# A change to a kernel

A Trainium2 kernel in Tile. Each change is traced through the code before it is run; then its result is given, and at the end why.

## The inputs

From the reference program:

~~~python
D_MODEL = 1024
BATCH = 1
SEQ = 256
DEPTH = 1
DEC_BATCH = 8
DEC_SEQ = 4
PAST_LEN = 1024
PAGE_SIZE = 128
CONV_DIM = 1024
CONV_WIDTH = 3
HEAD_DIM = 64
N_SLOTS = 8
GROUPS = ((128, 1), (512, 4), (2048, 16))
N_GROUPS = 3
ATTN_DIM = N_GROUPS * N_SLOTS * HEAD_DIM
ATTN_OUT = N_SLOTS * HEAD_DIM
Q_BLOCK = 128
PROJ_COLS = 3 * CONV_DIM + 3 * ATTN_DIM + 2 * D_MODEL
PEER_HEADS = 8
PEER_NKEYS = 128
PEER_EXPERTS = PEER_NKEYS * PEER_NKEYS
PEER_QDIM = 256
PEER_HALF = PEER_QDIM // 2
PEER_TOPK = 16
PEER_CHUNK = 256
EPS = 1e-6
kernel_name = 'hybrid_conv_dilated_attn_peer_step'
_drawn_inputs = setup_inputs
def setup_inputs(seed: int = 0) -> dict:
    key = jax.random.key(seed)
    ks = jax.random.split(key, 20)
    def nrm(k, shape, scale):
        return jax.random.normal(k, shape, jnp.float32) * scale
    def kvbuf(k, win):
        return nrm(k, (DEPTH, DEC_BATCH, min(win, PAST_LEN), 2, N_SLOTS, HEAD_DIM), 1.0)
    return {
        'x_prompt': nrm(ks[0], (BATCH, SEQ, D_MODEL), 1.0),
        'x_sample': nrm(ks[1], (DEC_BATCH, DEC_SEQ, D_MODEL), 1.0),
        'cache_kv_w128': kvbuf(ks[2], GROUPS[0][0]),
        'cache_kv_w512': kvbuf(ks[3], GROUPS[1][0]),
        'cache_kv_w2048': kvbuf(ks[4], GROUPS[2][0]),
        'state_conv': nrm(ks[5], (DEPTH, DEC_BATCH, CONV_WIDTH - 1, CONV_DIM), 1.0),
        'norm1_g': 1.0 + nrm(ks[6], (DEPTH, D_MODEL), 0.02),
        'w_in': nrm(ks[7], (DEPTH, D_MODEL, PROJ_COLS), D_MODEL ** -0.5),
        'conv_w': nrm(ks[8], (DEPTH, CONV_WIDTH, CONV_DIM), CONV_WIDTH ** -0.5),
        'w_out_a': nrm(ks[9], (DEPTH, CONV_DIM, D_MODEL), CONV_DIM ** -0.5),
        'w_out_b': nrm(ks[10], (DEPTH, ATTN_OUT, D_MODEL), ATTN_OUT ** -0.5),
        'w_o': nrm(ks[11], (DEPTH, D_MODEL, D_MODEL), D_MODEL ** -0.5),
        'norm2_g': 1.0 + nrm(ks[12], (DEPTH, D_MODEL), 0.02),
        'peer_wq': nrm(ks[13], (DEPTH, D_MODEL, PEER_HEADS * PEER_QDIM), D_MODEL ** -0.5),
        'peer_keys': nrm(ks[14], (DEPTH, 2, PEER_HEADS, PEER_NKEYS, PEER_HALF), PEER_HALF ** -0.5),
        'peer_u': nrm(ks[15], (DEPTH, PEER_EXPERTS, D_MODEL), D_MODEL ** -0.5),
        'peer_v': nrm(ks[16], (DEPTH, PEER_EXPERTS, D_MODEL), 0.3),
        'final_g': 1.0 + nrm(ks[17], (D_MODEL,), 0.02),
    }
def setup_inputs(seed=0):
    import zlib
    import numpy as np
    out = dict(_drawn_inputs(seed))
    spreads = {}
    factors = {'norm2_g': 2.813, 'final_g': 2.85}
    for name, (base, spread) in spreads.items():
        noise = np.random.default_rng([zlib.crc32(name.encode()), seed]).standard_normal(out[name].shape)
        drawn = base * np.exp(spread * noise) if base else spread * noise
        out[name] = __import__('jax').numpy.asarray(drawn.astype(out[name].dtype))
    for name, factor in factors.items():
        out[name] = (out[name] * factor).astype(out[name].dtype)
    return out
~~~

## The kernel

This version passes the check below. Parts that the changes do not touch are left out, as marked.

~~~python
from contextlib import ExitStack
import numpy as np
import concourse.bass as bass
import concourse.tile as tile
from concourse import bacc as _bacc
from concourse import mybir
from concourse.bass_utils import run_bass_kernel_spmd
F32 = mybir.dt.float32
F32R = mybir.dt.float32r
F16 = mybir.dt.float16
I32 = mybir.dt.int32
U32 = mybir.dt.uint32
AF = mybir.ActivationFunctionType
OP = mybir.AluOpType
AX = mybir.AxisListType
P = 128
D = 1024
NT = 288
NP = 256
NS = 32
KT = 8
SLOTS = 8
HD = 64
GROUPS = ((128, 1), (512, 4), (2048, 16))
PAST = 1024
EPS = 1e-6
HEADS = 8
TOPK = 16
NEXP = 16384
BIG = 1.0e30
CHUNK_G = (0, 1, 1, 1, 1, 2, 2)
SLOPES = [2.0 ** (-(s + 1)) for s in range(SLOTS)]
B_Q, B_K, B_V, B_CONV, B_AG, B_BG, B_WQ, B_U, B_VT = (
    0, 12, 24, 36, 60, 76, 96, 112, 240)
B_WO = 88
N_BLOCKS = 368
GT = 4
GSCALE = 16384.0
class Banks:
    def __init__(self, pool, tag, n, w=512):
        self.pool, self.tag, self.n, self.w, self.free, self.made, self.back = pool, tag, n, w, n, 0, 0
    def get(self):
        assert self.free > 0, self.tag
        self.free -= 1
        self.made += 1
        return self.pool.tile([P, self.w], F32, tag=self.tag, name=f"{self.tag}{self.made}", bufs=self.n)
    def put(self, n=1, later=False):
        if later:
            self.back += n
        else:
            self.free += n
    def tick(self):
        self.free += self.back
        self.back = 0
def emit(ctx, tc, a):
    nc = tc.nc
    V, S, T, G, SY = nc.vector, nc.scalar, nc.tensor, nc.gpsimd, nc.sync
    ctx.enter_context(tc.manual_schedule())
    cp = ctx.enter_context(tc.tile_pool(name="cp", bufs=1))
    wp = ctx.enter_context(tc.tile_pool(name="wp", bufs=1))
    ps = ctx.enter_context(tc.tile_pool(name="ps", bufs=1, space=bass.MemoryType.PSUM))
    acc = Banks(ps, "acc", 2)
    psb = ExitStack()
    bg = Banks(psb.enter_context(tc.tile_pool(name="psb", bufs=1, space=bass.MemoryType.PSUM)), "bg", 6)
    cst = cp.tile([P, 49], F32, name="cst")
    ident = cp.tile([P, P], F32, tag="id", name="ident")
    sum4, iota16, eps = cst[:, 0:32], cst[:, 32:48], cst[:, 48:49]
    p2 = ctx.enter_context(tc.tile_pool(name="p2", bufs=1))
    raws, halves = {}, {}
    loaded, split = [0], [0]
    RAW, SPLIT = 4, 3
    pool_lo = set(range(B_WQ + 5, B_U + 48, 2))
    def load_to(n):
        while loaded[0] < min(n, N_BLOCKS):
            i = loaded[0]
            raws[i] = wp.tile([P, D], F32, tag="raw", name=f"raw{i}", bufs=RAW)
            SY.dma_start(raws[i], a["wpack"][i])
            loaded[0] += 1
    def split_next():
        i = split[0]
        load_to(i + 1)
        hi = wp.tile([P, D], F32R, tag="whi", name=f"whi{i}", bufs=SPLIT)
        lo = wp.tile([P, D], F32R, tag="wlo", name=f"wlo{i}", bufs=SPLIT)
        raw = raws.pop(i)
        S.copy(hi, raw)
        (G if i in pool_lo else V).tensor_sub(lo, raw, hi.bitcast(F32))
        halves[i] = (hi, lo)
        split[0] += 1
        load_to(i + 1 + RAW)
    def split_ahead(b):
        while split[0] < N_BLOCKS and split[0] < b + SPLIT:
            split_next()
    def weights(b):
        split_ahead(b)
        return halves.pop(b)
    def mm3(out, w, x, first, last):
        (wh, wl), (xh, xl) = w, x
        T.matmul(out, wh, xh, start=first, stop=False)
        T.matmul(out, wh, xl, start=False, stop=False)
        T.matmul(out, wl, xh, start=False, stop=last)
    class Flow:
        def __init__(self):
            self.gens, self.pools = [], [bg]
        def add(self, g, every=1, after=0):
            self.gens.append([g, every, after, None])
        def step(self):
# ... lines 107 to 120 left out
        def drain(self):
            n = 0
            while self.gens:
                self.step()
                n += 1
                assert n < 10000, [(e[0].__name__, e[0].gi_frame.f_lineno, e[0].gi_frame.f_locals.get('s'), e[0].gi_frame.f_locals.get('st')) for e in self.gens] + [(x.tag, x.free) for x in self.pools]
            return n
    flow = Flow()
    def square_by(t, r, v):
        if t.shape[1] == 1:
            V.scalar_tensor_tensor(t, r, r, v, op0=OP.mult, op1=OP.mult)
        else:
            V.tensor_mul(t, r, r)
            V.tensor_mul(t, t, v)
    def rstd(pool, ss, name):
        w, n = ss.shape
        v, r, t = (pool.tile([P, n], F32, tag=f"rs_{c}", name=f"{name}_{c}", bufs=2)[:w] for c in "vrt")
        V.tensor_scalar(v, ss, 1.0 / D, EPS, op0=OP.mult, op1=OP.add)
        S.activation(t, ss, AF.Sqrt, bias=eps[:w], scale=1.0 / D)
        V.reciprocal(r, t)
        square_by(t, r, v)
        V.scalar_tensor_tensor(r, t, -3.0, r, op0=OP.add, op1=OP.mult)
        square_by(t, r, v)
        V.tensor_scalar(t, t, -12.0, 1.0 / 16.0, op0=OP.add, op1=OP.mult)
        V.tensor_mul(r, r, t)
        return r
    copies = []
    for g, (wb, step) in enumerate(((128, 124), (512, 254), (1024, 255))):
        for b in range(8):
            for r in range(0, wb - 4, step):
                copies.append((g, b, r, step))
    copies.sort(key=lambda c: (-c[0], c[1], c[2]))
    ncopied = [0]
    def copy_some(n):
        for _ in range(n):
            if ncopied[0] < len(copies):
                g, b, r, step = copies[ncopied[0]]
                SY.dma_start(a[f"kvs{g}"][b, r:r + step, :], a[f"cache{g}"][b, 4 + r:4 + r + step, :])
                ncopied[0] += 1
    x2d = a["x2_spill"]
    px = ctx.enter_context(tc.tile_pool(name="px", bufs=1))
    bias = px.tile([P, KT * NT], F32, tag="x", name="bias")
    ca = ExitStack()
    pa = ca.enter_context(tc.tile_pool(name="pa", bufs=1, side="right"))
    if True:
        with ExitStack() as c1:
            hH = p2.tile([P, KT, NT], F32R, tag="hi", name="hH")
            xf = p2.tile([P, KT, NT], F32, tag="lo", name="xf")
            uxH = pa.tile([P, KT, NT], F32R, tag="hi", name="uxH")
            uxL = pa.tile([P, KT, NT], F32R, tag="lo", name="uxL")
            ss = cp.tile([P, 3], F32, name="n1s")
            p1 = c1.enter_context(tc.tile_pool(name="p1", bufs=1))
            qT = p1.tile([P, 12, NT], F32, tag="qk", name="qT", bufs=2)
            kT = p1.tile([P, 12, NT], F32, tag="qk", name="kT", bufs=2)
            vn = p1.tile([P, 2, 1536], F32, tag="vn", name="vn")
            vs = p1.tile([96, 512], F32, name="vs")
            oT = p1.tile([P, 4, NT], F32, tag="oT", name="oT")
            biasP, biasS = bias[:, 0:1152], bias[:, 1152:2240]
            convw = p1.tile([P, 8, 3], F32, name="convw")
            stT = p1.tile([P, 8, 8, 2], F32, name="stT")
            cvo = p1.tile([P, 8, 18], F32, name="cvo")
            ones = p1.tile([P, P], F32, name="ones")
            g1T = p1.tile([P, KT], F32, name="g1T")
# ... lines 184 to 189 left out
            G.dma_start(cst, a["consts"][:, 128:177])
            G.dma_start(ident, a["consts"][:, 0:128])
            load_to(RAW)
            S.activation(ss[:1, 0:1], ones[:1, 0:1], AF.Sqrt)
            heat = bg.get()
            for _ in range(20):
                T.matmul(heat[:, :P], ones, ones, start=True, stop=True)
            bg.put()
            split_next()
            for k in range(KT):
                S.activation(uxH[:, k, :], xf[:, k, :], AF.Copy, scale=g1T[:, k:k + 1])
                V.scalar_tensor_tensor(uxL[:, k, :], xf[:, k, :], g1T[:, k:k + 1], uxH[:, k, :].bitcast(F32),
                                       op0=OP.mult, op1=OP.subtract)
            V.memset(bias[:, 1152:1153], 0.0)
            split_next()
            split_next()
            G.dma_start(biasS, a["biasS"])
            G.dma_start(biasP, a["biasP"])
            G.dma_start(convw, a["conv_wT"])
            G.dma_start(stT.rearrange("p a b c -> p a (b c)"), a["stateT"])
            wk = c1.enter_context(tc.tile_pool(name="wk", bufs=2))
            sc_t = Banks(wk, "sc", 3)
            pt_t = Banks(wk, "pt", 2)
            flow.pools += [sc_t, pt_t]
            clk = [0]
            xin = [(uxH, uxL)]
            def proj(b, banks=acc):
                w = weights(b)
                xH, xL = xin[0]
                clk[0] = b
                o = banks.get()
                for k in range(KT):
                    if k == KT // 2:
                        flow.step()
                    s = slice(k * P, (k + 1) * P)
                    if b:
                        mm3(o[:, :NT], (w[0][:, s], w[1][:, s]), (xH[:, k, :], xL[:, k, :]), k == 0, k == KT - 1)
                        continue
                    T.matmul(o[:, :NT], w[0][:, s], xH[:, k, :], start=k == 0, stop=False)
                    T.matmul(o[:, :NT], w[0][:, s], xL[:, k, :], start=False, stop=False)
                for k in range(0 if b else KT):
                    s = slice(k * P, (k + 1) * P)
                    T.matmul(o[:, :NT], w[1][:, s], xH[:, k, :], start=False, stop=k == KT - 1)
                return o[:, :NT]
            kvt = {}
            kv_n = [0]
            KV = 2
            def kv_load(n):
                while kv_n[0] < min(n, 28):
                    i = kv_n[0]
                    st, ch = divmod(i % 14, 7)
                    if i < 14 and i % 4 >= 2:
                        kvt[i] = pa.tile([P, KT * NT], F32, tag=("hi", "lo")[i % 2], name=f"kv{i}")[:, :2048]
                    else:
                        kvt[i] = wk.tile([P, 2048], F32, tag="kv", name=f"kv{i}", bufs=KV)
                    G.dma_start(kvt[i], a["kc" if i < 14 else "vc"][st, ch])
                    kv_n[0] += 1
            def softmax(t, n, name):
                m = wk.tile([P, 1], F32, tag="sm_m", name=f"{name}_m", bufs=4)
                l = wk.tile([P, 1], F32, tag="sm_l", name=f"{name}_l", bufs=4)
                V.reduce_max(m, t[:, :n], axis=AX.X)
                V.tensor_scalar_mul(m, m, -0.125)
                yield
                S.activation(t[:, :n], t[:, :n], AF.Exp, bias=m, scale=0.125, accum_out=l)
                yield
                V.reciprocal(l, l)
                V.tensor_scalar_mul(t[:, :n], t[:, :n], l)
                yield
            def attn_prompt(t, s):
                pr, hf = divmod(s, 2)
                rows = slice(64 * hf, 64 * hf + 64)
                nk = t + 1
                nb, w = 3 * nk, nk * P
                n = nb * P
                off = 0 if t == 0 else 384
                yield lambda: bg.free >= (nk if vdone[0] else nk + 1) and sc_t.free >= 1
                sc_t.free -= 1
                pb = [bg.get() for _ in range(nk)]
                for g in range(3):
                    dst = pb[0][:, g * w:(g + 1) * w] if t == 0 or g < 2 else pb[1][:, :w]
                    T.matmul(dst, qT[rows, g * 4 + pr, t * P:(t + 1) * P], kT[rows, g * 4 + pr, 0:w],
                             start=True, stop=True)
                yield
                sc = wk.tile([P, 1024], F32, tag="sc", name=f"sc{t}_{s}", bufs=sc_t.n)
                n1 = n if t == 0 else 512
                V.scalar_tensor_tensor(sc[:, :n1], biasP[:, off:off + n1], -8.0 * SLOPES[s], pb[0][:, :n1],
                                       op0=OP.mult, op1=OP.add)
                if t:
                    V.scalar_tensor_tensor(sc[:, 512:768], biasP[:, off + 512:off + 768], -8.0 * SLOPES[s],
                                           pb[1][:, :256], op0=OP.mult, op1=OP.add)
                bg.put(nk, later=True)
                yield from softmax(sc, n, f"pp{t}_{s}")
                yield lambda: bg.free >= nk and pt_t.free >= 1 and vdone[0]
                pt_t.free -= 1
                pt = wk.tile([P, 8, P], F32, tag="pt", name=f"pt{t}_{s}", bufs=pt_t.n)
                tbs = []
                for j0 in range(0, nb, 4):
                    j1 = min(nb, j0 + 4)
                    tb = bg.get()
                    tbs.append((tb, j0, j1))
                    for j in range(j0, j1):
                        T.transpose(tb[:, (j - j0) * P:(j - j0 + 1) * P], sc[:, j * P:(j + 1) * P], ident)
                sc_t.put(1, later=True)
                yield
                for tb, j0, j1 in tbs:
                    S.copy(pt[:, j0:j1, :].rearrange("p a b -> p (a b)"), tb[:, :(j1 - j0) * P])
                    bg.put(1, later=True)
                yield lambda: bg.free >= 1 and vdone[0]
                o = bg.get()
                for j in range(nb):
                    g, kb = divmod(j, nk)
                    T.matmul(o[rows, :P], vn[:, kb, g * 512 + s * HD:g * 512 + (s + 1) * HD], pt[:, j, :],
                             start=j == 0, stop=j == nb - 1)
                pt_t.put(1, later=True)
                yield
                V.tensor_copy(oT[rows, pr, t * P:(t + 1) * P], o[rows, :P])
                punits[0] += 1
                bg.put(1, later=True)
            sps = {}
            def sample_scores():
                for st in range(2):
                    qbd = []
                    for g in range(3):
                        qb = wk.tile([P, 4, 4, SLOTS, 4], F32, tag=f"qbd{g}", name=f"qbd{st}_{g}", bufs=1)
                        V.memset(qb, 0.0)
                        for pr in range(4):
                            for hf in range(2):
                                rows = slice(64 * hf, 64 * hf + 64)
                                c0 = NP + st * 16
                                V.tensor_copy(qb[rows, pr, :, 2 * pr + hf, :],
                                              qT[rows, g * 4 + pr, c0:c0 + 16].rearrange("p (b t) -> p b t", b=4))
                        qbd.append(qb)
                    yield lambda: bg.free >= 2
                    pb = [bg.get(), bg.get()]
                    for ch in range(7):
                        i = st * 7 + ch
                        kv_load(i + 1)
                        yield lambda: clk[0] >= 12 + 2 * i
                        kc = kvt.pop(i).rearrange("p (a b c) -> p a b c", a=4, b=4)
                        g = CHUNK_G[ch]
                        dst = pb[ch // 4][:, (ch % 4) * P:(ch % 4 + 1) * P]
                        for pr in range(4):
                            for b in range(4):
                                T.matmul(dst[32 * b:32 * b + 32, :], qbd[g][:, pr, b].rearrange("p s t -> p (s t)"),
                                         kc[:, pr, b, :], start=pr == 0, stop=pr == 3, tile_position=(0, 32 * b))
                        kv_load(min(i + 5, 14) if i < 12 else i + 3)
                        yield
                    while not kdone[0]:
                        yield
                    for g in range(3):
                        for pr in range(4):
                            for b in range(4):
                                T.matmul(pb[1][32 * b:32 * b + 32, 384 + 32 * g:416 + 32 * g],
                                         qbd[g][:, pr, b].rearrange("p s t -> p (s t)"), kT[:, g * 4 + pr, NP:NT],
                                         start=pr == 0, stop=pr == 3, tile_position=(0, 32 * b))
                    sps[st] = pb
                    yield
            def sample_rest(st):
                while st not in sps:
                    yield
                yield lambda: sc_t.free >= 1
                sc_t.free -= 1
                pb = sps[st]
                sc = wk.tile([P, 1024], F32, tag="sc", name=f"scS{st}", bufs=sc_t.n)
                V.tensor_add(sc[:, 0:512], pb[0], biasS[:, 0:512])
                V.tensor_add(sc[:, 512:896], pb[1][:, 0:384], biasS[:, 512:896])
                V.tensor_add(sc[:, 896:992], pb[1][:, 384:480], biasS[:, 896 + 96 * st:992 + 96 * st])
                bg.put(2, later=True)
                yield
                yield from softmax(sc, 992, f"ss{st}")
                while 1 not in sps or not vdone[0] or pv_next[0] < st and ch_next[0] < 4:
                    yield
                yield lambda: bg.free >= 3 and pt_t.free >= 1
                pt_t.free -= 1
                pt = wk.tile([P, 8, P], F32, tag="pt", name=f"ptS{st}", bufs=pt_t.n)
                ptn = wk.tile([96, P], F32, tag="ptn", name=f"ptn{st}", bufs=2)
                tbs = [bg.get() for _ in range(3)]
                for j in range(7):
                    T.transpose(tbs[j // 4][:, (j % 4) * P:(j % 4 + 1) * P], sc[:, j * P:(j + 1) * P], ident)
                T.transpose(tbs[2][:96, :P], sc[:, 896:992], ident)
                sc_t.put(1, later=True)
                yield
                S.copy(pt[:, 0:4, :].rearrange("p a b -> p (a b)"), tbs[0])
                S.copy(pt[:, 4:7, :].rearrange("p a b -> p (a b)"), tbs[1][:, :384])
                S.copy(ptn, tbs[2][:96, :P])
                bg.put(3, later=True)
                while pv_next[0] < st:
                    yield
                yield lambda: bg.free >= 1
                o = bg.get()
                for ch in range(7):
                    i = 14 + st * 7 + ch
                    kv_load(i + 1)
                    yield lambda: clk[0] >= 14 + 2 * i
                    vc = kvt.pop(i).rearrange("p (a b) -> p a b", a=4)
                    for b in range(4):
                        T.matmul(o[32 * b:32 * b + 32, :], pt[:, ch, 32 * b:32 * b + 32], vc[:, b, :],
                                 start=ch == 0, stop=False, tile_position=(0, 32 * b))
                    kv_load(i + 1 + KV)
                    ch_next[0] = ch
                    yield
                pv_next[0] += 1
                pt_t.put(1, later=True)
                for b in range(4):
                    T.matmul(o[32 * b:32 * b + 32, :], ptn[:, 32 * b:32 * b + 32], vs,
                             start=False, stop=True, tile_position=(0, 32 * b))
                yield lambda: sc_t.free >= 1
                sc_t.free -= 1
                on = wk.tile([P, 1024], F32, tag="sc", name=f"on{st}", bufs=sc_t.n)
                V.tensor_copy(on[:, :512], o)
                bg.put(1, later=True)
                yield lambda: bg.free >= 1
                tb = bg.get()
                for pr in range(4):
                    T.transpose(tb[:, pr * P:(pr + 1) * P], on[:, pr * P:(pr + 1) * P], ident)
                sc_t.put(1, later=True)
                yield
                for pr in range(4):
                    for hf in range(2):
                        rows = slice(64 * hf, 64 * hf + 64)
                        c0 = NP + st * 16
                        src = tb[rows, pr * P:(pr + 1) * P].rearrange("p (b s t) -> p b s t", b=4, s=8)
                        V.tensor_copy(oT[rows, pr, c0:c0 + 16].rearrange("p (b t) -> p b t", b=4),
                                      src[:, :, 2 * pr + hf, :])
                bg.put(1, later=True)
                sdone.add(st)
            kdone, vdone, sdone, pv_next, ch_next, punits = [False], [False], set(), [0], [0], [0]
            kv_load(2)
            diag = wk.tile([P, NT], F32, tag="t", name="diag", bufs=5)
            rrow = wk.tile([P, NT], F32, tag="t", name="rrow", bufs=5)
            ssum = wk.tile([P, NT], F32, tag="t", name="ssum", bufs=5)
            for k in range(KT):
                q = wk.tile([P, NT], F32, tag="t", name=f"sq{k}", bufs=5) if k else ssum
                S.activation(q, xf[:, k, :], AF.Square)
                if k:
                    V.tensor_add(ssum, ssum, q)
            hL = p2.tile([P, KT, NT], F32R, tag="lo", name="hL")
            def normalise():
                for k in range(0, KT, 2):
                    ks = slice(k, k + 2)
                    x = wk.tile([P, 1024], F32, tag="sc", name=f"xs{k}", bufs=sc_t.n)[:, :2 * NT]
                    x = x.rearrange("p (k c) -> p k c", k=2)
                    V.tensor_add(x, uxH[:, ks].bitcast(F32), uxL[:, ks].bitcast(F32))
                    yield
                    V.tensor_mul(x, x, rrow[:, None].broadcast_to([P, 2, NT]))
                    S.copy(hH[:, ks], x)
                    yield
                    V.tensor_sub(hL[:, ks], x, hH[:, ks].bitcast(F32))
                    yield
            early = []
            for i in range(12):
                o = proj(B_Q + i, bg if i < 3 else acc)
                if i < 3:
                    early.append(o)
                    if i < 2:
                        continue
                    b = bg.get()
                    for t in range(3):
                        w = P if t < 2 else NS
                        T.matmul(b[:w, t:t + 1], ssum[:, t * P:t * P + w], ones[:, 0:1], start=True, stop=True)
                    V.tensor_copy(ss[:, 0:2], b[:, 0:2])
                    V.tensor_copy(ss[:NS, 2:3], b[:NS, 2:3])
                    bg.put()
                    rs = rstd(cp, ss, "n1")
                    for t in range(3):
                        w = P if t < 2 else NS
                        V.tensor_scalar_mul(diag[:w, t * P:t * P + w], ident[:w, :w], rs[:w, t:t + 1])
                    continue
                if i == 3:
                    b = bg.get()
                    for t in range(3):
                        w = P if t < 2 else NS
                        T.matmul(b[:, t * P:t * P + w], ones[:w], diag[:w, t * P:t * P + w], start=True, stop=True)
                    S.copy(rrow, b[:, :NT])
                    bg.put()
                    flow.add(normalise())
                    for j, x in enumerate(early):
                        V.tensor_mul(qT[:, j, :], x, rrow)
                        bg.put()
                V.tensor_mul(qT[:, i, :], o, rrow)
                acc.put()
            flow.drain()
            xin[0] = (hH, hL)
            kv_load(4)
            flow.add(sample_scores())
            for i in range(12):
                flow.step()
                S.copy(kT[:, i, :], proj(B_K + i))
                acc.put()
            kdone[0] = True
            S.dma_start(a["kT_out"], kT)
            def v_nat(g, vt):
                prev = None
                for t in range(4):
                    if prev is not None:
                        pb, pt_, w = prev
                        dst = vn[:, pt_, g * 512:(g + 1) * 512] if pt_ < 2 else vs[32 * g:32 * g + 32, :]
                        S.copy(dst, pb[:w, :])
                        bg.put(1, later=True)
                        S.dma_start(a["v_out"][pt_ * P:pt_ * P + w, g * 512:(g + 1) * 512], dst)
                    if t < 3:
                        yield lambda: bg.free >= 1
                        b = bg.get()
                        w = P if t < 2 else NS
                        for i in range(4):
                            T.transpose(b[:w, i * P:(i + 1) * P], vt[i][:, t * P:t * P + w], ident)
                        prev = (b, t, w)
                        if t == 2:
                            vcount[0] += 1
                            yield
                if g == 2:
                    vdone[0] = True
            oH = p1.tile([P, 4, NT], F32R, name="oH")
            oL = p1.tile([P, 4, NT], F32R, name="oL")
            def split_o():
                yield lambda: punits[0] == 16
                S.copy(oH[:, :, :NP], oT[:, :, :NP])
                yield
                V.tensor_sub(oL[:, :, :NP], oT[:, :, :NP], oH[:, :, :NP].bitcast(F32))
                yield lambda: len(sdone) == 2
                S.copy(oH[:, :, NP:], oT[:, :, NP:])
                V.tensor_sub(oL[:, :, NP:], oT[:, :, NP:], oH[:, :, NP:].bitcast(F32))
            def prompt_all():
                units = [(0, s) for s in range(8)] + [(1, s) for s in range(8)]
                for u in units:
                    flow.add(attn_prompt(*u))
                    yield
                    yield
            flow.add(sample_rest(0))
            flow.add(sample_rest(1))
            flow.add(prompt_all())
            flow.add(split_o())
            vcount = [0]
            for g in range(3):
                vt = []
                for i in range(4):
                    flow.step()
                    while i >= 1 and vcount[0] < g:
                        flow.step()
                    v = wk.tile([P, NT], F32, tag="t", name=f"vt{g}_{i}", bufs=5)
                    S.copy(v, proj(B_V + g * 4 + i))
                    acc.put()
                    vt.append(v)
                flow.gens.insert(0, [v_nat(g, vt), 1, 0, None])
            while any(i in kvt for i in range(12)):
                flow.step()
            zH = pa.tile([P, KT, NT], F32R, tag="hi", name="zH")
            zL = pa.tile([P, KT, NT], F32R, tag="lo", name="zL")
            def conv(c):
                flow.step()
                cc = proj(B_CONV + 3 * c)
                cs = wk.tile([P, NT], F32, tag="t", name=f"cs{c}", bufs=5)
                S.copy(cs, cc)
                acc.put()
                flow.step()
                hh = proj(B_CONV + 3 * c + 1)
                ep = wk.tile([P, 2 + NP], F32, tag="ep", name=f"ep{c}", bufs=1)
                es = wk.tile([P, 8, 6], F32, tag="es", name=f"es{c}", bufs=1)
# ... lines 548 to 555 left out
                y = wk.tile([P, NT], F32, tag="t", name=f"cy{c}", bufs=5)
# ... lines 557 to 559 left out
                for i in (1, 2):
                    V.scalar_tensor_tensor(yp, ep[:, i:i + NP], convw[:, c, i:i + 1], yp, op0=OP.mult, op1=OP.add)
                    V.scalar_tensor_tensor(ysm, es[:, :, i:i + 4], convw[:, c, i:i + 1], ysm, op0=OP.mult, op1=OP.add)
                V.tensor_copy(cvo[:, c, 0:2], ep[:, NP:NP + 2])
                V.tensor_copy(cvo[:, c, 2:18].rearrange("p (b t) -> p b t", b=8), es[:, :, 4:6])
                V.tensor_mul(y, y, bb)
                acc.put()
                S.copy(zH[:, c, :], y)
                V.tensor_sub(zL[:, c, :], y, zH[:, c, :].bitcast(F32))
            for c in range(8):
# ... lines 570 to 572 left out
            mix = p1.tile([P, KT, NT], F32, tag="mix", name="mix")
            def gate_a(c, e):
                V.scalar_tensor_tensor(mix[:, c, :], e, 1.0, mix[:, c, :], op0=OP.add, op1=OP.mult)
                yield
            for c in range(8):
                flow.step()
                w = weights(B_AG + 2 * c)
                clk[0] = B_AG + 2 * c
                o = acc.get()
                for k in range(KT):
                    if k == KT // 2:
                        flow.step()
                    s = slice(k * P, (k + 1) * P)
                    mm3(o[:, :NT], (w[0][:, s], w[1][:, s]), (zH[:, k, :], zL[:, k, :]), k == 0, k == KT - 1)
                S.activation(mix[:, c, :], o[:, :NT], AF.Copy, scale=0.5)
# ... lines 588 to 590 left out
                e = wk.tile([P, NT], F32, tag="t", name=f"ga{c}", bufs=5)
                S.activation(e, gp, AF.Tanh, scale=0.5)
                acc.put()
                flow.add(gate_a(c, e))
            clk[0] = B_BG
            flow.drain()
            x2T = px.tile([P, KT, NT], F32, tag="x", name="x2T")
            G.dma_start(x2T, a["xT"])
            mixH = pa.tile([P, KT, NT], F32R, tag="hi", name="mixH")
            mixL = pa.tile([P, KT, NT], F32R, tag="lo", name="mixL")
            def gate_b(c, e, yb):
                V.scalar_tensor_tensor(e, e, 1.0, yb, op0=OP.add, op1=OP.mult)
                V.tensor_add(mix[:, c, :], mix[:, c, :], e)
                yield
                S.copy(mixH[:, c, :], mix[:, c, :])
                V.tensor_sub(mixL[:, c, :], mix[:, c, :], mixH[:, c, :].bitcast(F32))
            for c in range(0, 8, 2):
# ... lines 608 to 610 left out
                for f in range(2):
# ... lines 612 to 615 left out
                    yb = wk.tile([P, NT], F32, tag="t", name=f"yb{c}_{f}", bufs=5)
# ... lines 617 to 619 left out
                for f in range(2):
                    flow.step()
                    gp = proj(B_BG + 3 * (c // 2) + 1 + f)
                    e = wk.tile([P, NT], F32, tag="t", name=f"gb{c}_{f}", bufs=5)
# ... lines 624 to 631 left out
    ps2 = ctx.enter_context(tc.tile_pool(name="ps2", bufs=1, space=bass.MemoryType.PSUM))
    bg = Banks(ps2, "bh", 2)
    wide = Banks(ps2, "wide", 2, 1024)
    kp = ctx.enter_context(tc.tile_pool(name="kp", bufs=1))
    h2rep = kp.tile([P, D], F32, name="h2rep")
    ct2 = ExitStack()
    pt2 = ct2.enter_context(tc.tile_pool(name="pt2", bufs=1))
    g2T = pt2.tile([P, KT], F32, name="g2T")
    G.dma_start(g2T, a["g2T"])
    g2n = pt2.tile([P, D], F32, name="g2n")
    G.dma_start(g2n, a["g2n"])
    u2H = pt2.tile([P, KT, NT], F32R, name="u2H")
    u2L = pt2.tile([P, KT, NT], F32R, name="u2L")
    ssum = pt2.tile([P, NT], F32, name="ssum")
    ones = pt2.tile([P, P], F32, name="ones2")
    diag = pt2.tile([P, NP], F32, name="diag2")
    rrow = pt2.tile([P, NP], F32, name="rrow2")
    ss4 = pt2.tile([P, 4, NS], F32, name="ss4")
    xs4 = pt2.tile([P, KT, 4, NS], F32, name="xs4")
    x2 = [pt2.tile([P, D], F32, name=f"x2_{t}") for t in range(3)]
    uH = p2.tile([P, KT, NT], F32R, tag="hi", name="h2H")[:, :, :NP]
    uL = p2.tile([P, KT, NT], F32R, tag="lo", name="h2L")[:, :, :NP]
    V.memset(ones, 1.0)
    for c in range(8):
# ... lines 656 to 665 left out
        q = pt2.tile([P, NT], F32, tag="sq2", name=f"sq2_{c}", bufs=2) if c else ssum
# ... lines 667 to 671 left out
    def norm2():
# ... lines 673 to 678 left out
        ss = pt2.tile([P, 3], F32, name="n2s")
# ... lines 680 to 691 left out
        for k in range(0, KT, 2):
            h = pt2.tile([P, 2, NP], F32, tag="h2t", name=f"h2t{k}", bufs=2)
# ... lines 694 to 713 left out
    eidx = kp.tile([P, 32], I32, name="eidx")
    gateS = kp.tile([P, 32], F32, name="gateS")
    idxT = kp.tile([P, NP // GT, 2, GT], F16, name="idxT")
    gaT = kp.tile([P, NP // GT, 2, GT], F16, name="gaT")
    iotaR = kp.tile([P, P, 2], F16, name="iotaR")
# ... lines 719 to 722 left out
    tk = ct.enter_context(tc.tile_pool(name="tk", bufs=1, side="right"))
    keys = tk.tile([P, 16, P], F32, name="keys")
    G.dma_start(keys, a["keysT"])
    qh = tk.tile([P, 16, NT], F32, name="qh")
    scores = [tk.tile([P, 16, P], F32, tag="s", name=f"s_p{t}", bufs=2) for t in range(2)]
    scored = [0]
    def topk(s, nh, name, outs, ready):
        v = tk.tile([P, 8, 2, TOPK], F32, tag="v", name=f"{name}_v", bufs=2)
        ix = tk.tile([P, 8, 2, TOPK], U32, tag="ix", name=f"{name}_ix", bufs=2)
        ixf = tk.tile([P, 8, 2, TOPK], F32, tag="ixf", name=f"{name}_ixf", bufs=1)
        def top16(rows, cost):
            for src, vv, ii in rows:
                V.max(vv[:, 0:8], src)
# ... lines 736 to 753 left out
        cand = tk.tile([P, 8, TOPK, TOPK], F32, tag="cand", name=f"{name}_c", bufs=1)
# ... lines 755 to 760 left out
        sv = tk.tile([P, 8, TOPK], F32, tag="sv", name=f"{name}_sv", bufs=1)
        pos = tk.tile([P, 8, TOPK], U32, tag="pos", name=f"{name}_pos", bufs=1)
# ... lines 763 to 765 left out
        pa_ = tk.tile([P, 2, 8, TOPK], U32, tag="pab", name=f"{name}_pab", bufs=1)
        pf = tk.tile([P, 2, 8, TOPK], F32, tag="pf", name=f"{name}_pf", bufs=1)
# ... lines 768 to 771 left out
        ex = tk.tile([P, 8, TOPK], F32, tag="ex", name=f"{name}_ex", bufs=1)
# ... lines 773 to 775 left out
        for f in range(2):
            for h0 in range(0, nh, 4):
                hn = min(nh, h0 + 4) - h0
                hs = slice(h0, h0 + hn)
                eq = tk.tile([P, 4, TOPK, TOPK], F32, tag="eq", name=f"{name}_eq{f}_{h0}", bufs=1)
# ... lines 781 to 788 left out
        l = tk.tile([P, 8], F32, tag="l", name=f"{name}_l", bufs=1)
# ... lines 790 to 794 left out
    def topk_all():
        for t in range(2):
            r = [tk.tile([P, 8, TOPK], F32, tag=f"r{i}", name=f"r{t}_{i}", bufs=1) for i in range(3)]
# ... lines 798 to 804 left out
            gs = tk.tile([P, P], F32, tag="gs", name=f"gs{t}", bufs=1)
# ... lines 806 to 811 left out
        s = tk.tile([P, 16, P], F32, tag="s", name="s_smp", bufs=2)
# ... lines 813 to 820 left out
        i1s = tk.tile([P, 2, TOPK], F32, name="i1s")
        i2s = tk.tile([P, 2, TOPK], F32, name="i2s")
        yield from topk(s, 2, "ts", (i1s, i2s, gateS.rearrange("p (h k) -> p h k", h=2)), lambda h: True)
        V.scalar_tensor_tensor(i1s, i1s, 128.0, i2s, op0=OP.mult, op1=OP.add)
# ... lines 825 to 828 left out
    def topk_some(x):
        budget[0] = min(budget[0], 1.0) + x
        while budget[0] > 0 and not done[0]:
            r = next(gen, 0)
            if r == 0:
                done[0] = True
            elif r is None:
                return
            else:
                budget[0] -= r
    def key_scores(j0):
        for t in range(2):
            b = bg.get()
            for j in range(4):
                T.matmul(b[:, j * P:(j + 1) * P], qh[:, j0 + j, t * P:(t + 1) * P], keys[:, j0 + j, :],
                         start=True, stop=True)
            S.activation(scores[t][:, j0:j0 + 4, :].rearrange("p a b -> p (a b)"), b, AF.Copy, scale=r2[0][:, t:t + 1])
            bg.put()
        scored[0] = j0 + 4
# ... lines 848 to 868 left out
        g, dst = gated[0], act[i // 64][:, i % 64, :]
# ... lines 870 to 877 left out
    def place_new(u, full):
        tt = slice(u * 8, u * 8 + 8)
        f = full.rearrange("p (t i) -> p i t", t=8)
        for c in range(2):
            n = min(max(held[0] - 64 * c, 0), 64)
            if n < 64:
                S.activation(act[c][:, n:, tt], f[:, 64 * c + n:64 * c + 64, :], AF.Copy, scale=1.0 / GSCALE)
    def place_held(u, full):
        tt = slice(u * 8, u * 8 + 8)
        f = full.rearrange("p (t i) -> p i t", t=8)
        for c in range(2):
            n = min(max(held[0] - 64 * c, 0), 64)
            if n:
                sl = act[c][:, :n, tt]
                V.scalar_tensor_tensor(sl, f[:, 64 * c:64 * c + n, :], 1.0 / GSCALE, sl, op0=OP.mult, op1=OP.mult)
        wide.put()
        gated[0] = u * 8 + 8
    def gates():
        def hot(u):
            z = u % 3
            e = hots[:, 0:z + 2:z + 1].rearrange("p f (q i t) -> p f q i t", q=2, t=2)
            w = (hots[:, 6:8].rearrange("p a b -> p (a b)") if z == 2 else wgts[:, z]).rearrange(
                "p (f q i t) -> p f q i t", f=2, q=2, t=2)
            sh = [P, 2, 2, P, 2]
            V.tensor_tensor(e, iotaR[:, None, None].broadcast_to(sh),
                            idxT[:, u].rearrange("p f (q o t) -> p f q o t", o=1, t=2).broadcast_to(sh), op=OP.is_equal)
            V.tensor_tensor(w, e[:, 0:1].broadcast_to(sh),
                            gaT[:, u].rearrange("p f (q o t) -> p f q o t", o=1, t=2).broadcast_to(sh), op=OP.mult)
            return e, w
# ... lines 907 to 926 left out
    def gate_some(i):
        n = 3 + NP // GT
        while stepped[0] < min(n, (i - first[0]) * n / (124 - first[0])):
            assert next(gg, 1) is None
            stepped[0] += 1
# ... lines 932 to 935 left out
    pact0 = ctx.enter_context(tc.tile_pool(name="pact0", bufs=1))
    act[0] = pact0.tile([P, 64, NP], F32, name="act0")
    for i in range(128):
        if not done[0]:
            topk_some(1.6 if i % 2 else 2.4)
        elif gg is None:
            ct.close()
            pact1 = ra.enter_context(tc.tile_pool(name="pact1", bufs=1, side="right"))
            act[1] = pact1.tile([P, 64, NP], F32, name="act1")
            oh = coh.enter_context(tc.tile_pool(name="oh", bufs=1))
            wgts = oh.tile([P, 2, 1024], F16, name="wgts")
            hots = px.tile([P, 8, 512], F16, tag="x", name="hots")
# ... lines 948 to 970 left out
    p3 = ctx.enter_context(tc.tile_pool(name="p3", bufs=1))
    vacc = [wide.get() for _ in range(2)]
    wsp = {}
    aa = px.tile([P, 2, 2, 2 * NP], F32R, tag="x", name="aa")
    def split_w(i):
        if i >= P or i in wsp:
            return
        src = act[i // 64][:, i % 64:i % 64 + 2, :].rearrange("p a b -> p (a b)")
        ah, al = aa[:, i // 2 % 2, 0, :], aa[:, i // 2 % 2, 1, :]
        S.copy(ah, src)
        V.tensor_sub(al, src, ah.bitcast(F32))
        for j in range(2):
            wsp[i + j] = (ah[:, j * NP:(j + 1) * NP], al[:, j * NP:(j + 1) * NP])
    def run_v(i):
        wh, wl = weights(B_VT + i)
        ah, al = wsp.pop(i)
        for t in range(2):
            tt = slice(t * P, (t + 1) * P)
            for j, (x, w) in enumerate(((ah, wh), (ah, wl), (al, wh))):
                for n in range(2):
                    nn = slice(n * 512, (n + 1) * 512)
                    T.matmul(vacc[t][:, nn], x[:, tt], w[:, nn], start=i == 0 and j == 0, stop=i == 127 and j == 2)
    accS = p3.tile([P, D], F32, name="accS")
    G.memset(accS, 0.0)
    G.dma_start(accS[:NS, :], x2d[NP:NT, :])
    def sparse():
        prev = None
        for j in range(34):
            if j < 32:
                gt = p2.tile([P, 2 * D], F32, tag=("hi", "lo")[j % 2], name=f"gt{j}")
                G.indirect_dma_start(out=gt, out_offset=None, in_=a["uv"],
                                     in_offset=bass.IndirectOffsetOnAxis(ap=eidx[:, j:j + 1], axis=0))
            if prev is not None:
                pg, pj = prev
                dot = p3.tile([P, 1], F32, tag="dot", name=f"dot{pj}", bufs=2)
# ... lines 1006 to 1016 left out
    def finish(x, t):
        w = x.shape[0]
        ss = p3.tile([P, 1], F32, tag="fss0", name=f"fss{t}", bufs=2)[:w]
        S.activation(fin[:w, D:], x, AF.Square, accum_out=ss)
        r = rstd(p3, ss, f"fin{t}")
        V.scalar_tensor_tensor(x, x, r, fin[:w, :D], op0=OP.mult, op1=OP.mult)
        SY.dma_start(a["y"][t * P:t * P + w, :], x)
    sp = sparse()
    steps = lambda i: max(i - 2, 0) * 4 // 7
    V_END = 126
    split_w(0)
    for i in range(V_END):
# ... lines 1029 to 1033 left out
        if i == 120:
            assert next(sp, 1) == 1
            fin = p2.tile([P, 2 * D], F32, tag="hi", name="fin")
            x2f = p2.tile([P, 2, D], F32, tag="lo", name="x2f")
# ... lines 1038 to 1051 left out
    def run_tail(t, nn):
        tt = slice(t * P, (t + 1) * P)
        o = vacc[t][:, nn]
        for i in range(2):
            (ah, al), (wh, wl) = wsp[126 + i], ws[i]
            for j, (x, w) in enumerate(((ah, wh), (ah, wl), (al, wh))):
                T.matmul(o, x[:, tt], w[:, nn], start=False, stop=i == 1 and j == 2)
    def add_rows(t, nn):
        V.tensor_add(x2f[:, t, nn], x2f[:, t, nn], vacc[t][:, nn])
        ss = p3.tile([P, 1], F32, tag=f"fss{nn.start}", name=f"fss{t}_{nn.start}", bufs=2)
        S.activation(fin[:, D + nn.start:D + nn.stop], x2f[:, t, nn], AF.Square, accum_out=ss)
        return ss
# ... lines 1064 to 1067 left out
    sums = [[], []]
# ... lines 1069 to 1071 left out
    def row_scale(t):
        V.tensor_add(sums[t][0], sums[t][0], sums[t][1])
        return rstd(p3, sums[t][0], f"fin{t}")
    def write_rows(t, nn, r):
        V.scalar_tensor_tensor(x2f[:, t, nn], x2f[:, t, nn], r, fin[:, nn], op0=OP.mult, op1=OP.mult)
        SY.dma_start(a["y"][t * P:(t + 1) * P, nn], x2f[:, t, nn])
# ... lines 1078 to 1088 left out
    def cols(w, k, tiles):
        return np.ascontiguousarray(w.reshape(k, P, tiles, P).transpose(2, 1, 0, 3)).reshape(tiles, P, k * P)
# ... lines 1091 to 1094 left out
    bg = np.concatenate([wb[:, None], win[68:76].reshape(4, 2, P, D)], 1).reshape(12, P, D)
    bg = np.concatenate([bg, cols(f["w_o"][0], KT, 8)], 0)
# ... lines 1097 to 1135 left out
    def dist_mask(dq, win, dil):
        ok = (dq >= 0) & (dq <= win) & (dq % dil == 0)
        return np.where(ok, dq.astype(np.float32), np.float32(BIG))
# ... lines 1139 to 1149 left out
    for st in range(2):
# ... lines 1151 to 1156 left out
OUTS = {"y": (NT, D), "kT_out": (P, 12, NT), "v_out": (NT, 1536), "conv_out": (P, 8, 18),
        "kvs0": (8, 124, D), "kvs1": (8, 508, D), "kvs2": (8, 1020, D)}
def build(d, extra=None):
    nc = _bacc.Bacc("TRN2", target_bir_lowering=False, num_devices=1)
    a = {k: nc.dram_tensor(k, v.shape, mybir.dt.from_np(v.dtype), kind="ExternalInput").ap() for k, v in d.items()}
    for k, s in {**OUTS, **(extra or {})}.items():
        a[k] = nc.dram_tensor(k, s, F32, kind="ExternalOutput").ap()
    a["x2_spill"] = nc.dram_tensor("x2_spill", (NT, D), F32, kind="Internal").ap()
    with tile.TileContext(nc) as tc, ExitStack() as ctx:
        emit(ctx, tc, a)
    return nc
# ... lines 1168 to 1172 left out
    kT = np.asarray(r["kT_out"])
# ... lines 1174 to 1188 left out
~~~

## The check

Each version is built for the chip and then run in the instruction-level simulator with its race detector on. The run must end, and the outputs must be finite and agree with the reference within bounds. A version can fail by a data race, a semaphore race, a deadlock, NaN or inf, wrong values, a read of memory that it has not written, or a refusal by the build. The simulator fills memory that was never written with NaN and refuses most reads of bytes that still belong to an earlier tile. Tile gives a tile its slot at its first write; tiles of one tag take their slots in the order in which the code first writes them, while other ready work may be reordered; a deadlock over slots is found when the kernel is built.

## Change 1, to the kernel above

~~~diff
--- before.py
+++ after.py
@@ -208,7 +208,7 @@
             G.dma_start(convw, a["conv_wT"])
             G.dma_start(stT.rearrange("p a b c -> p a (b c)"), a["stateT"])
             wk = c1.enter_context(tc.tile_pool(name="wk", bufs=2))
-            sc_t = Banks(wk, "sc", 3)
+            sc_t = Banks(wk, "sc", 4)
             pt_t = Banks(wk, "pt", 2)
             flow.pools += [sc_t, pt_t]
             clk = [0]
@@ -255,55 +255,71 @@
                 V.reciprocal(l, l)
                 V.tensor_scalar_mul(t[:, :n], t[:, :n], l)
                 yield
-            def attn_prompt(t, s):
-                pr, hf = divmod(s, 2)
-                rows = slice(64 * hf, 64 * hf + 64)
+            def attn_prompt(t, pr):
+                heads = (2 * pr, 2 * pr + 1)
+                rows = (slice(0, 64), slice(64, 128))
                 nk = t + 1
                 nb, w = 3 * nk, nk * P
                 n = nb * P
                 off = 0 if t == 0 else 384
-                yield lambda: bg.free >= (nk if vdone[0] else nk + 1) and sc_t.free >= 1
-                sc_t.free -= 1
-                pb = [bg.get() for _ in range(nk)]
-                for g in range(3):
-                    dst = pb[0][:, g * w:(g + 1) * w] if t == 0 or g < 2 else pb[1][:, :w]
-                    T.matmul(dst, qT[rows, g * 4 + pr, t * P:(t + 1) * P], kT[rows, g * 4 + pr, 0:w],
+                yield lambda: bg.free >= (nk + 1 if vdone[0] else nk + 2) and sc_t.free >= 2
+                sc_t.free -= 2
+                pb = [bg.get() for _ in range(nk + 1)]
+                if t == 0:
+                    spots = [(h, g, pb[h][:, g * w:(g + 1) * w]) for g in range(3) for h in range(2)]
+                else:
+                    spots = [(0, 2, pb[1][:, 0:w]), (1, 0, pb[2][:, 0:w]), (0, 0, pb[0][:, 0:w]),
+                             (1, 1, pb[2][:, w:2 * w]), (0, 1, pb[0][:, w:2 * w]), (1, 2, pb[1][:, w:2 * w])]
+                for h, g, dst in spots:
+                    T.matmul(dst, qT[rows[h], g * 4 + pr, t * P:(t + 1) * P], kT[rows[h], g * 4 + pr, 0:w],
                              start=True, stop=True)
                 yield
-                sc = wk.tile([P, 1024], F32, tag="sc", name=f"sc{t}_{s}", bufs=sc_t.n)
-                n1 = n if t == 0 else 512
-                V.scalar_tensor_tensor(sc[:, :n1], biasP[:, off:off + n1], -8.0 * SLOPES[s], pb[0][:, :n1],
-                                       op0=OP.mult, op1=OP.add)
-                if t:
-                    V.scalar_tensor_tensor(sc[:, 512:768], biasP[:, off + 512:off + 768], -8.0 * SLOPES[s],
-                                           pb[1][:, :256], op0=OP.mult, op1=OP.add)
-                bg.put(nk, later=True)
-                yield from softmax(sc, n, f"pp{t}_{s}")
-                yield lambda: bg.free >= nk and pt_t.free >= 1 and vdone[0]
-                pt_t.free -= 1
-                pt = wk.tile([P, 8, P], F32, tag="pt", name=f"pt{t}_{s}", bufs=pt_t.n)
-                tbs = []
-                for j0 in range(0, nb, 4):
-                    j1 = min(nb, j0 + 4)
-                    tb = bg.get()
-                    tbs.append((tb, j0, j1))
-                    for j in range(j0, j1):
-                        T.transpose(tb[:, (j - j0) * P:(j - j0 + 1) * P], sc[:, j * P:(j + 1) * P], ident)
-                sc_t.put(1, later=True)
-                yield
-                for tb, j0, j1 in tbs:
-                    S.copy(pt[:, j0:j1, :].rearrange("p a b -> p (a b)"), tb[:, :(j1 - j0) * P])
-                    bg.put(1, later=True)
-                yield lambda: bg.free >= 1 and vdone[0]
-                o = bg.get()
-                for j in range(nb):
-                    g, kb = divmod(j, nk)
-                    T.matmul(o[rows, :P], vn[:, kb, g * 512 + s * HD:g * 512 + (s + 1) * HD], pt[:, j, :],
-                             start=j == 0, stop=j == nb - 1)
-                pt_t.put(1, later=True)
-                yield
-                V.tensor_copy(oT[rows, pr, t * P:(t + 1) * P], o[rows, :P])
-                punits[0] += 1
+                scs = []
+                for h in range(2):
+                    sc = wk.tile([P, 992], F32, tag="sc", name=f"sc{t}_{heads[h]}", bufs=sc_t.n)
+                    n1 = n if t == 0 else 512
+                    V.scalar_tensor_tensor(sc[:, :n1], biasP[:, off:off + n1], -8.0 * SLOPES[heads[h]],
+                                           pb[h * nk][:, :n1], op0=OP.mult, op1=OP.add)
+                    if t:
+                        V.scalar_tensor_tensor(sc[:, 512:768], biasP[:, off + 512:off + 768],
+                                               -8.0 * SLOPES[heads[h]], pb[1][:, h * w:(h + 1) * w],
+                                               op0=OP.mult, op1=OP.add)
+                    scs.append(sc)
+                bg.put(nk + 1, later=True)
+                sm = [softmax(scs[h], n, f"pp{t}_{heads[h]}") for h in range(2)]
+                while True:
+                    if [next(x, 1) for x in sm] == [1, 1]:
+                        break
+                    yield
+                o = None
+                for j0 in range(0, nb, 3):
+                    yield lambda: bg.free >= (3 if o is None else 2) and pt_t.free >= 1 and vdone[0]
+                    pt_t.free -= 1
+                    pt = wk.tile([P, 8, P], F32, tag="pt", name=f"pt{t}_{pr}_{j0}", bufs=pt_t.n)
+                    tbs = []
+                    for h in range(2):
+                        tb = bg.get()
+                        tbs.append(tb)
+                        for j in range(3):
+                            T.transpose(tb[:, j * P:(j + 1) * P], scs[h][:, (j0 + j) * P:(j0 + j + 1) * P], ident)
+                    if o is None:
+                        o = bg.get()
+                    if j0 + 3 == nb:
+                        sc_t.put(2, later=True)
+                    yield
+                    for h in range(2):
+                        S.copy(pt[:, 4 * h:4 * h + 3, :].rearrange("p a b -> p (a b)"), tbs[h][:, :3 * P])
+                    bg.put(2, later=True)
+                    yield
+                    for j in range(j0, j0 + 3):
+                        g, kb = divmod(j, nk)
+                        for h in range(2):
+                            T.matmul(o[rows[h], :P], vn[:, kb, g * 512 + heads[h] * HD:g * 512 + (heads[h] + 1) * HD],
+                                     pt[:, 4 * h + j - j0, :], start=j == 0, stop=j == nb - 1)
+                    pt_t.put(1, later=True)
+                yield
+                V.tensor_copy(oT[:, pr, t * P:(t + 1) * P], o[:, :P])
+                punits[0] += 2
                 bg.put(1, later=True)
             sps = {}
             def sample_scores():
@@ -350,7 +366,7 @@
                 yield lambda: sc_t.free >= 1
                 sc_t.free -= 1
                 pb = sps[st]
-                sc = wk.tile([P, 1024], F32, tag="sc", name=f"scS{st}", bufs=sc_t.n)
+                sc = wk.tile([P, 992], F32, tag="sc", name=f"scS{st}", bufs=sc_t.n)
                 V.tensor_add(sc[:, 0:512], pb[0], biasS[:, 0:512])
                 V.tensor_add(sc[:, 512:896], pb[1][:, 0:384], biasS[:, 512:896])
                 V.tensor_add(sc[:, 896:992], pb[1][:, 384:480], biasS[:, 896 + 96 * st:992 + 96 * st])
@@ -395,7 +411,7 @@
                              start=False, stop=True, tile_position=(0, 32 * b))
                 yield lambda: sc_t.free >= 1
                 sc_t.free -= 1
-                on = wk.tile([P, 1024], F32, tag="sc", name=f"on{st}", bufs=sc_t.n)
+                on = wk.tile([P, 992], F32, tag="sc", name=f"on{st}", bufs=sc_t.n)
                 V.tensor_copy(on[:, :512], o)
                 bg.put(1, later=True)
                 yield lambda: bg.free >= 1
@@ -427,7 +443,7 @@
             def normalise():
                 for k in range(0, KT, 2):
                     ks = slice(k, k + 2)
-                    x = wk.tile([P, 1024], F32, tag="sc", name=f"xs{k}", bufs=sc_t.n)[:, :2 * NT]
+                    x = wk.tile([P, 992], F32, tag="sc", name=f"xs{k}", bufs=sc_t.n)[:, :2 * NT]
                     x = x.rearrange("p (k c) -> p k c", k=2)
                     V.tensor_add(x, uxH[:, ks].bitcast(F32), uxL[:, ks].bitcast(F32))
                     yield
@@ -510,9 +526,11 @@
                 S.copy(oH[:, :, NP:], oT[:, :, NP:])
                 V.tensor_sub(oL[:, :, NP:], oT[:, :, NP:], oH[:, :, NP:].bitcast(F32))
             def prompt_all():
-                units = [(0, s) for s in range(8)] + [(1, s) for s in range(8)]
+                units = [(0, s) for s in range(4)] + [(1, s) for s in range(4)]
                 for u in units:
                     flow.add(attn_prompt(*u))
+                    yield
+                    yield
                     yield
                     yield
             flow.add(sample_rest(0))
~~~

### Trace

1. The hunks in order.
- `sc_t = Banks(wk, "sc", 4)`: tag "sc" gets four slots in pool `wk`.
- `attn_prompt(t, pr)`: two heads per unit; `nk + 1` score banks from `bg` (PSUM tag "bg", 6 banks); a `spots` list fixes matmul order and columns; two `sc` tiles of [P, 992]; two softmax generators in step; per round of three key blocks one `pt` tile, two `tb` banks; one `o` bank for both heads; `punits[0] += 2`.
- `scS`, `on`, `xs`: width 1024 becomes 992, tag "sc".
- `prompt_all`: 8 units, four yields each.

2. SBUF. Tag "sc" before: 3 × 4096 = 12288 bytes per partition. After: 4 × 992 × 4 = 4 × 3968 = 15872, a growth of 3584 bytes. 3968 is 124 × 32, so padding adds nothing. The total is not formed here. The narrowing suggests little room, so a refusal stays possible, but no printed line shows it. Widths used: `sc[:, 896:992]`, `on[:, :512]`, `2 * NT` = 576, prompt n = 384 or 768. All fit in 992.

3. Score matmuls, t = 0. nk = 1, w = 128, `pb` has two banks. Order: (h0,g0) to pb[0][0:128], (h1,g0) to pb[1][0:128], then g1 at 128:256, g2 at 256:384. Head 0 reads `qT[0:64]`, `kT[0:64]`; head 1 reads partitions 64:128. By the Trainium skill, "TensorE: Matmul & The Clock Gate", the row tile follows the operands' start partition, so head 0 is row tile 0 and head 1 is row tile 64, and matmuls in different row groups run concurrently. Here each row tile has its own bank. No bank is shared for t = 0.

4. Score matmuls, t = 1. nk = 2, w = 256, three banks. In order:
- m1: h0, g2, pb[1][0:256], row tile 0
- m2: h1, g0, pb[2][0:256], row tile 64
- m3: h0, g0, pb[0][0:256], row tile 0
- m4: h1, g1, pb[2][256:512], row tile 64
- m5: h0, g1, pb[0][256:512], row tile 0
- m6: h1, g2, pb[1][256:512], row tile 64
Each output has M = 128 query columns, so it covers all four quadrants. m1 and m6 write the same bank pb[1], same partitions, from different row tiles.

5. Is m6 ordered after m1 finishes? The Trainium skill, "PSUM — Partial Sum Buffer", states that different row tiles cannot access one bank at the same time and that software must synchronise them; two such writes into one bank and quadrant were measured to raise the collision error. Disjoint columns do not help, because the unit of collision is bank × quadrant. All six are `T.matmul` on one queue, issued with no `yield` and no other engine between them. Tile gives two TensorE instructions queue order only, which does not cover row tiles. The tensor page says matmuls start and end in program order, but that orders start with start and end with end, not the end of m1 with the start of m6. The spacing appears meant to rely on m3 following m1 on row tile 0 and m4 preceding m6 on row tile 64. That is timing; no semaphore wait and no separate PSUM tile stands between m1 and m6. In the earlier code every bank of a unit was written from one `rows` slice only, so this pairing is new. An unordered pair of writes to pb[1] is emitted in each of the four t = 1 units.

6. Flags on those banks. Every score matmul has `start=True, stop=True`. The start clears bits, not data, so m6 leaves m1's columns 0:256 intact. Values would be right if the collision were absent.

7. Bias add. t = 0: `pb[h * nk]` is pb[0], pb[1], columns 0:384, all written. t = 1: `pb[0]` and `pb[2]`, columns 0:512 (g0, g1), then `pb[1][:, h * w:(h + 1) * w]` for g2 into sc 512:768. The layout agrees with step 4, and `biasP` offsets 384 to 1152 are unchanged. Each instruction has one PSUM input.

8. Softmax loop. A bare `yield` returns None, so `[None, None]` comes three times and `[1, 1]` on the fourth call. Tags "sm_m" and "sm_l" have 4 slots; each unit holds one of each per `sc` tile, and `sc_t` caps those at 4. In `normalise`, `xs` tiles rotate before attention begins, since `flow.drain()` precedes it.

9. Transposes and `pt`. t = 0: one round, j0 = 0, `j0 + 3 == nb` frees both `sc`. t = 1: rounds 0 and 3; the last reads sc columns 384:768, within n = 768. `tb[:, :384]` is fully written by three transposes with 128-partition inputs. Copies fill `pt[:, 0:3]` and `pt[:, 4:7]`; the matmuls read `4 * h + j - j0`, which is 0..2 and 4..6. Indices 3 and 7 are never read.

10. Shared `o` bank. Head 0 writes `o[0:64, :128]`, head 1 writes `o[64:128, :128]`. Both contract over 128 partitions of `vn` and `pt`, so these are column tiles of one row tile. The PSUM page allows different column tiles in one bank, and a start clears only the quadrants written: head 1's start at j = 0 clears quadrants 2 and 3, leaving head 0's bits. For t = 1, j = 5 gives g = 2, kb = 1, columns up to 1024 + 7 × 64 + 64 = 1536, the edge of `vn`. The final copy reads 128 partitions, all written. `punits` reaches 8 × 2 = 16, which `split_o` waits for.

11. Bank counting. `sample_scores` holds up to 4 banks until `sample_rest` adds them, which needs one `sc` slot. Before `vdone`, a prompt unit needs 3 or 4 free banks, leaving one for `v_nat`. Two units can hold all four `sc` slots waiting for three banks; the first needs 3 free, so state 0's banks are already returned, and state 1 holds 2 of 6, leaving 4. A t = 1 unit keeps `o` between rounds and needs two more. The body of `step` is left out, so the exact interleaving and slot order cannot be run. A stall is possible but not shown.

12. Weighing. The indexing, flags and written bytes close in steps 6 to 10. A space refusal (step 2) and a slot stall (step 11) would come first, at build, but neither follows from printed lines. The write pair m1 and m6 into pb[1] from row tiles 0 and 64 is emitted in every t = 1 unit with queue order alone. The forecast is a PSUM bank conflict reported as a data race at the first t = 1 unit.

Verdict before the run: it fails with a data race (chance of passing: 36 in 100).

### Result

The version failed with a data race.

~~~text
PsumBankConflict: PSUM bank conflict (core 0): PE WRITE(bg45_2611) and the earlier PE WRITE(bg45_2611) both use PSUM bank 5, partitions 0-31, and nothing orders them: the earlier instruction is PE instruction #1643 and engine PE is only synchronized with PE instructions through #1620. PSUM collision: two Tensor Engine matmuls from different row tiles (stationary operands at SBUF partitions 0 and 64, tiling mode 64x128) write the same PSUM bank quadrant (partitions 0-127 and 0-127) without ordering. The PE array runs different row tiles of one tiling mode concurrently; on trn2 this is NRT error 1004 (PSUM_COLLISION) at 4 or more fp32 columns per matmul and silently wrong sums at 1-2 columns.
Prior Instruction I-2613 :  PE Matmult out=[dt.float32@bg45_2611_set:[[512, 128], [1, 256]]] in=[dt.float32@kT_90_set+2304:[[3456, 64], [1, 256]], dt.float32@qT_89_set+2432:[[3456, 64], [1, 128]]] start_tensor_calc=True stop_tensor_calc=True tile_size=(64, 128) tile_position=(0, 0) 
Current Instruction I-2618 :  PE Matmult out=[dt.float32@bg45_2611_set+256:[[512, 128], [1, 256]]] in=[dt.float32@kT_90_set+223488:[[3456, 64], [1, 256]], dt.float32@qT_89_set+223616:[[3456, 64], [1, 128]]] start_tensor_calc=True stop_tensor_calc=True tile_size=(64, 128) tile_position=(64, 0)  update:S[PE_49]++1
~~~

## Trying a fix

Step 5 found it. I-2613 is m1 (`tile_position=(0, 0)`), I-2618 is m6 (`(64, 0)`, offset 256), both in bg45_2611; m1 is PE #1643, synchronization reaches only #1620. Head 1's third group needs its own fourth bank, with matching counts. Units of t = 0 already separate banks.

~~~diff
--- before.py
+++ after.py
@@ -263,12 +263,12 @@
                 n = nb * P
                 off = 0 if t == 0 else 384
-                yield lambda: bg.free >= (nk + 1 if vdone[0] else nk + 2) and sc_t.free >= 2
+                yield lambda: bg.free >= (2 * nk if vdone[0] else 2 * nk + 1) and sc_t.free >= 2
                 sc_t.free -= 2
-                pb = [bg.get() for _ in range(nk + 1)]
+                pb = [bg.get() for _ in range(2 * nk)]
                 if t == 0:
                     spots = [(h, g, pb[h][:, g * w:(g + 1) * w]) for g in range(3) for h in range(2)]
                 else:
                     spots = [(0, 2, pb[1][:, 0:w]), (1, 0, pb[2][:, 0:w]), (0, 0, pb[0][:, 0:w]),
-                             (1, 1, pb[2][:, w:2 * w]), (0, 1, pb[0][:, w:2 * w]), (1, 2, pb[1][:, w:2 * w])]
+                             (1, 1, pb[2][:, w:2 * w]), (0, 1, pb[0][:, w:2 * w]), (1, 2, pb[3][:, 0:w])]
                 for h, g, dst in spots:
                     T.matmul(dst, qT[rows[h], g * 4 + pr, t * P:(t + 1) * P], kT[rows[h], g * 4 + pr, 0:w],
@@ -283,8 +283,8 @@
                     if t:
                         V.scalar_tensor_tensor(sc[:, 512:768], biasP[:, off + 512:off + 768],
-                                               -8.0 * SLOPES[heads[h]], pb[1][:, h * w:(h + 1) * w],
+                                               -8.0 * SLOPES[heads[h]], pb[h * nk + 1][:, :w],
                                                op0=OP.mult, op1=OP.add)
                     scs.append(sc)
-                bg.put(nk + 1, later=True)
+                bg.put(2 * nk, later=True)
                 sm = [softmax(scs[h], n, f"pp{t}_{heads[h]}") for h in range(2)]
                 while True:
~~~

Head 0 now writes only `pb[0]` and `pb[1]`, head 1 only `pb[2]` and `pb[3]`, so no score bank sees two row tiles. For t = 0 the counts stay 2 and 3; for t = 1 they become 4, or 5 before `vdone`, out of 6. A waiting unit holds no `sc` slot, and the other holders of banks can finish with what remains. The left-out body of `step` leaves a small risk of a stall, and a later fault may have been hidden. Chance of passing: 85 in 100.

The patched version passed the check.

The pass confirms separate score banks: a cure, though not run on a chip. Each t = 1 unit now takes four score banks, not three, and waits for four free banks, or five before `vdone`. The forecast's "head 1 only `pb[2]` and `pb[3]`" holds for t = 1; at t = 0 head 1 writes `pb[1]`. Its "waiting unit holds no `sc` slot" fits the score wait; the transpose wait holds two. The stall risk was guessed from the left-out `step`.

## Why change 1 failed

The rule is in the Trainium skill, "PSUM — Partial Sum Buffer": different row tiles must not access one bank together, and software must synchronise them. The original kernel was free of this fault because the score matmuls of a unit used a single `rows` slice.

On a chip an overlap at 256 columns raises error 1004. Whether the four intervening matmuls prevent the overlap was not run.

The trace in hindsight. The forecast was right. Steps 4 and 5 decided it.

One inference in step 11 is false: "needs 3 free, so state 0's banks are already returned". State 0 holds 2 of 6 banks, which leaves 4 free as long as state 1 has not taken its own 2, enough for a unit to proceed. That step also rested on the left-out `step`.

The failing version built and ran, so the space refusal and the build-time stall are ruled out for it. The patched version passed, so no second fault showed in the simulator. The lines of steps 8 to 10 stand unchanged in it.

To carry over. When a change issues matmuls whose operands start at different partitions (row tiles such as 0 and 64) with no wait between them, list every PSUM tile with the row tiles that write it. Disjoint columns and a few matmuls in between do not order two row tiles of one tiling mode that write the same quadrant of one bank; give each its own tile, or put a wait or an explicit drain between them.
